# A change to a kernel

A Trainium2 kernel in raw Bass. Each change is traced through the code before it is run; then its result is given, and at the end why.

## The inputs

From the reference program:

~~~python
D_MODEL = 1024
BATCH = 1
SEQ = 1024
DEPTH = 2
N_POOL_LAYERS = DEPTH // 2
N_ATTN_LAYERS = DEPTH - N_POOL_LAYERS
POOL_WINDOWS = (2, 4, 8, 16)
N_POOL_GROUPS = len(POOL_WINDOWS)
POOL_GROUP_WIDTH = D_MODEL // N_POOL_GROUPS
HEAD_DIM = 64
N_HEADS = D_MODEL // HEAD_DIM
Q_BLOCK = 128
ATTN_SCALE = HEAD_DIM ** -0.5
NEG_BIG = -1e30
N_GROUPS = 4
EXPERTS_PER_GROUP = 4
N_EXPERTS = N_GROUPS * EXPERTS_PER_GROUP
TOP_K = 2
D_EXPERT = D_MODEL // 4
EPS = 1e-6
kernel_name = "yoco_pool_fox_hmoe_trunk"
_drawn_inputs = setup_inputs
def setup_inputs(seed: int = 0) -> dict:
    key = jax.random.key(seed)
    ks = jax.random.split(key, 21)
    f32 = jnp.float32
    D = D_MODEL
    HD_ALL = N_HEADS * HEAD_DIM
    GW = POOL_GROUP_WIDTH
    def nrm(k, shape, fan_in):
        return jax.random.normal(k, shape, f32) * fan_in ** -0.5
    def gain(k, shape):
        return 1.0 + 0.02 * jax.random.normal(k, shape, f32)
    return {
        "x": jax.random.normal(ks[0], (BATCH, SEQ, D), f32),
        "mix_norm": gain(ks[1], (DEPTH, D)),
        "ffn_norm": gain(ks[2], (DEPTH, D)),
        "pool_w": nrm(ks[3], (N_POOL_LAYERS, N_POOL_GROUPS, GW, GW), GW),
        "pool_scale": 0.5 + 0.05 * jax.random.normal(ks[4], (N_POOL_LAYERS, D), f32),
        "kv_norm": gain(ks[5], (D,)),
        "w_k": nrm(ks[6], (D, HD_ALL), D),
        "w_v": nrm(ks[7], (D, HD_ALL), D),
        "w_f": nrm(ks[8], (D, N_HEADS), D),
        "b_f": 2.0 + 0.5 * jax.random.normal(ks[9], (N_HEADS,), f32),
        "w_q": nrm(ks[10], (N_ATTN_LAYERS, D, HD_ALL), D),
        "w_o": nrm(ks[11], (N_ATTN_LAYERS, HD_ALL, D), HD_ALL),
        "router_g": nrm(ks[12], (DEPTH, D, N_GROUPS), D),
        "router_g_b": 0.01 * jax.random.normal(ks[13], (DEPTH, N_GROUPS), f32),
        "router_e": nrm(ks[14], (DEPTH, D, N_EXPERTS), D),
        "router_e_b": 0.01 * jax.random.normal(ks[15], (DEPTH, N_EXPERTS), f32),
        "w_gate": nrm(ks[16], (DEPTH, N_EXPERTS, D, D_EXPERT), D),
        "w_up": nrm(ks[17], (DEPTH, N_EXPERTS, D, D_EXPERT), D),
        "w_down": nrm(ks[18], (DEPTH, N_EXPERTS, D_EXPERT, D), D_EXPERT),
        "final_norm": gain(ks[19], (D,)),
    }
def setup_inputs(seed=0):
    import zlib
    import numpy as np
    out = dict(_drawn_inputs(seed))
    spreads = {}
    factors = {'kv_norm': 3.462, 'router_g_b': 4.47, 'router_e_b': 3.584, 'final_norm': 2.836}
    for name, (base, spread) in spreads.items():
        noise = np.random.default_rng([zlib.crc32(name.encode()), seed]).standard_normal(out[name].shape)
        drawn = base * np.exp(spread * noise) if base else spread * noise
        out[name] = __import__('jax').numpy.asarray(drawn.astype(out[name].dtype))
    for name, factor in factors.items():
        out[name] = (out[name] * factor).astype(out[name].dtype)
    return out
~~~

## The kernel

This version passes the check below. Parts that the changes do not touch are left out, as marked.

~~~python
import concourse.bass as bass
from concourse import mybir
F32 = mybir.dt.float32
F32R = mybir.dt.float32r
BF16 = mybir.dt.bfloat16
I32 = mybir.dt.int32
U32 = mybir.dt.uint32
ALU = mybir.AluOpType
ACT = mybir.ActivationFunctionType
AX = mybir.AxisListType
P = 128
S = 1024
D = 1024
T = S // P
K = D // P
HEADS, HD = 16, 64
# ... lines 17 to 19 left out
NE = G * E
FE = 256
KF = FE // P
TOPK = 2
BLOCKS = (TOPK * S + NE * (P - 1)) // P
# ... lines 25 to 28 left out
CH = 2048
# ... lines 30 to 32 left out
def trunk(nc, x, mix_norm, ffn_norm, pool_w, pool_scale, kv_norm, w_k, w_v, w_f, b_f, w_q, w_o,
          router_g, router_g_b, router_e, router_e_b, w_gate, w_up, w_down, final_norm, out):
    start = (nc.sbuf_base + 31) // 32 * 32
    REG = 32768
    R = [start, start + REG, start + 2 * REG]
    RAW0 = start + 3 * REG
    SPL0 = RAW0 + 6 * CH * 4
    SMALL0 = SPL0 + 6 * CH * 4
    small_at = [SMALL0]
    def at(name, shape, dtype, offset):
        return nc.alloc_sbuf_tensor_at(name, shape, dtype, offset=offset)
# ... lines 44 to 48 left out
    def small(name, shape, dtype=F32):
        t = at(name, shape, dtype, small_at[0])
        small_at[0] += size(shape, dtype)
        return t
# ... lines 53 to 60 left out
    w_hi = at("w_hi", [P, 3, CH], F32R, SPL0)
    w_lo = at("w_lo", [P, 3, CH], F32R, SPL0 + 3 * CH * 4)
    ident = small("ident", [P, P])
    ones = small("ones", [P, P])
    before = small("before", [P, P])
    upto = small("upto", [P, P])
# ... lines 67 to 69 left out
    stage = small("stage", [P, 4, 512], F32R)
    sumsq = small("sumsq", [P, T])
    inv = small("inv", [P, T])
    halfneg = small("halfneg", [P, T])
    gain_kv = small("gain_kv", [P, K])
    gain_q = small("gain_q", [P, K])
# ... lines 76 to 82 stand in the diff
    idx_now = small("idx_now", [P, 2], I32)
    idle = small("idle", [P, 1])
    limit = nc.sbuf_usable_end
    assert small_at[0] <= limit, small_at[0] - limit
    h0 = at("h0", [P, T, D], F32, R[0])
    h1 = at("h1", [P, T, D], F32, R[2])
    pool_x = at("pool_x", [P, T, D], F32, R[1])
    (band, band0, band_prev, dT_hi, dT_lo, gain_bc0, scale_bc, idx_row) = pack([
        ("band", [P, 4, P], F32), ("band0", [P, 4, P], F32), ("band_prev", [P, 4, P], F32),
# ... lines 92 to 97 stand in the diff
        m = {}
        def put(specs, offset, lim):
            for (name, shape, dtype), t in zip(specs, pack([(f"{n}_{L}", s, d) for n, s, d in specs], offset, lim)):
# ... lines 101 to 118 stand in the diff
    io4 = small("io4", [P, 4])
    thr = small("thr", [P, T])
    tokid = small("tokid", [P, T])
    assert small_at[0] <= limit, small_at[0] - limit
    hT_hi = at("hT_hi", [P, K, S], F32R, R[1])
    hT_lo = at("hT_lo", [P, K, S], F32R, R[2])
    (q1, q2, k1, k2) = pack([(n, [P, 2, S], F32R) for n in ("q1", "q2", "k1", "k2")], R[1], R[2])
    val = at("val", [P, T, D], F32, R[0])
    o_tok = at("o_tok", [P, T, D], F32, R[2])
    probs = at("probs", [P, 2, S], F32, RAW0 + 2 * CH * 4)
    probsT = at("probsT", [P, 2, S], F32, RAW0 + 3 * CH * 4)
# ... lines 130 to 136 stand in the diff
    ps = nc.alloc_psum_tensor("ps", [P, 8, 512], F32)
    def banks(a, n=1):
        return ps[:, a:a + n, :].rearrange("p b n -> p (b n)")
    xn_d = nc.dram_tensor("xn_d", [S, D], F32)
    y_d = nc.dram_tensor("y_d", [BLOCKS * P, D], F32)
    h_d = nc.dram_tensor("h_d", [S, D], F32)
# ... lines 143 to 146 left out
    def sem(name):
        return nc.alloc_semaphore(name=name)
    consts = sem("consts")
    x_in = [sem(f"x_in{t}") for t in range(T)]
    gains_in = sem("gains_in")
    loaded = [[sem(f"loaded{s}_{q}") for q in range(2)] for s in range(3)]
    hi_done = [sem(f"hi_done{s}") for s in range(3)]
    lo_done = [sem(f"lo_done{s}") for s in range(3)]
    used = [sem(f"used{s}") for s in range(3)]
# ... lines 156 to 158 left out
    sq_done = sem("sq_done")
    inv_done = sem("inv_done")
    dve_step = sem("dve_step")
    pool_step = sem("pool_step")
    act_step = sem("act_step")
    barrier = sem("barrier")
# ... lines 165 to 170 left out
    xn_done = sem("xn_done")
    xn_out = [sem("xn_out0"), sem("xn_out1")]
# ... lines 173 to 190 left out
    act_done = sem("act_done")
    aT_ps = sem("aT_ps")
    aT_hi_done = sem("aT_hi_done")
# ... lines 194 to 203 stand in the diff
    hT_lo_done = sem("hT_lo_done")
    wf_done = sem("wf_done")
# ... lines 206 to 212 stand in the diff
    ones_out = sem("ones_out")
    v_ps = sem("v_ps")
    v_done = sem("v_done")
# ... lines 216 to 237 left out
    PROJ = []
# ... lines 239 to 243 left out
    M_MOE1 = tuple(nxt)
# ... lines 245 to 249 left out
    def load(sp, s, m, par, parts, needed=None):
        sp_wait(sp, lo_done[s], m, -1)
        if needed is not None:
            sp.sem_inc(slot_free, 1)
# ... lines 254 to 266 left out
    def hi(act, s, m, par, gain=None):
        act.wait_ge(loaded[s][par], loaded_value(m, par))
        sp_wait(act, used[s], m, 0)
        src = raw[:, raw_slot(s, par), :]
        if gain is None:
            return act.activation(w_hi[:, s, :], src, ACT.Copy).then_inc(hi_done[s], 1)
        n = CH // K
        for k in range(K):
            ins = act.activation(w_hi[:, s, k * n:(k + 1) * n], src[:, k * n:(k + 1) * n], ACT.Copy,
                                 scale=gain[:, k:k + 1])
        ins.then_inc(hi_done[s], 1)
    def lo(dve, s, m, par, gain=None):
        dve.wait_ge(hi_done[s], m + 1)
        src = raw[:, raw_slot(s, par), :]
        if gain is None:
            return dve.tensor_tensor(w_lo[:, s, :], src, w_hi[:, s, :].bitcast(F32), ALU.subtract)\
                      .then_inc(lo_done[s], 1)
        n = CH // K
        for k in range(K):
            ins = dve.scalar_tensor_tensor(out=w_lo[:, s, k * n:(k + 1) * n], in0=src[:, k * n:(k + 1) * n],
                                           scalar=gain[:, k:k + 1],
                                           in1=w_hi[:, s, k * n:(k + 1) * n].bitcast(F32),
                                           op0=ALU.mult, op1=ALU.subtract)
        ins.then_inc(lo_done[s], 1)
    def three(pe, o, a_hi, a_lo, b_hi, b_lo, first, last):
        pe.matmul(o, a_hi, b_hi, start=first, stop=False)
        pe.matmul(o, a_hi, b_lo, start=False, stop=False)
        return pe.matmul(o, a_lo, b_hi, start=False, stop=last)
    n_barrier = {}
    def meet(eng, key):
        n_barrier[key] = n_barrier.get(key, 0) + 1
        eng.drain().then_inc(barrier, 1)
        eng.wait_ge(barrier, 4 * n_barrier[key])
# ... lines 300 to 322 left out
    def count(eng, *counts):
        eng.drain()
        for sems, n in counts:
            for sm in sems:
                eng.sem_inc(sm, n)
# ... lines 328 to 335 left out
    def bc(ap, shape):
        return ap.to_broadcast(shape)
    block = nc.Block()
    block.__enter__()
    def sp_moe(sp, L):
# ... lines 341 to 356 left out
        def store_y(b, par):
            sp.wait_ge(y_act, L * BLOCKS + b + 1)
            sp.dma_start(y_d[bass.ds(b * P, P), :], m["y"][:, par, :]).then_inc(y_out[par], 16)
# ... lines 360 to 364 left out
        def skip(b):
            for by_parity in loaded:
                for q in range(2):
                    sp.sem_inc(by_parity[q], 32)
            for q in range(2):
                sp.sem_inc(y_out[q], 16)
        def skip_last():
            sp.sem_inc(y_out[0], 32)
            sp.sem_inc(y_out[1], 16)
# ... lines 374 to 377 left out
    def proj_load(sp, i):
        w = (w_v, w_k, w_q[0], w_o[0])[i // 4]
        s, m = PROJ[i]
        c = i % 4
        src = w.rearrange("(p k) n -> p k n", k=K)[:, :, c * 256:(c + 1) * 256]
        load(sp, s, m, m % 2, [src[:, 0:4, :], src[:, 4:8, :]])
    @block.sync
    def _(sp):
        for t in range(T):
            sp.dma_start(h0[:, t, :], x[0, t * P:(t + 1) * P, :]).then_inc(x_in[t], 16)
            if t == 0:
                sp.dma_start(gain_bc0[:, :], mix_norm[0:1, :].partition_broadcast(P)).then_inc(gains_in, 16)
            if t == 2:
                pw = pool_w[0].rearrange("g (c p) d -> p g c d", p=P)
                for j in range(2):
                    dst = raw[:, 0, j * CH // 2:(j + 1) * CH // 2].rearrange("p (g c d) -> p g c d", g=2, c=2)
                    sp.dma_start(dst, pw[:, 2 * j:2 * j + 2, :, :]).then_inc(loaded[0][0], 16)
# ... lines 395 to 401 stand in the diff
        for L in range(2):
            m = moe_mem[L]
            sp.wait_ge(barrier, 4 * (1 if L == 0 else 4))
            for dst, src in ((m["gain"][:, :], ffn_norm[L:L + 1, :].partition_broadcast(P)),
                             (m["wr"][:, :, 0:G], router_g[L].rearrange("(p k) n -> p k n", k=K)),
                             (m["wr"][:, :, G:G + NE], router_e[L].rearrange("(p k) n -> p k n", k=K)),
                             (m["br"][:, 0:G], router_g_b[L:L + 1, :].partition_broadcast(P)),
                             (m["br"][:, G:G + NE], router_e_b[L:L + 1, :].partition_broadcast(P))):
                sp.dma_start(dst, src).then_inc(gains_in, 16)
# ... lines 411 to 432 stand in the diff
                for u in range(4):
                    n = 4 * c + u
                    i, par = n // 2 % 8, n % 2
                    half = n % 2
# ... lines 437 to 440 left out
                    sp.dma_start(full[2 * i:2 * i + 2, :, cols].rearrange("h d n -> (h d) n"),
                                 stage[:, 2 * par + jf, :].bitcast(F32)).then_inc(kq_out[par], 16)
                    for z in range(2):
                        sp.dma_start(aug[2 * i + z, 0:HD, cols],
                                     stage[HD * z:HD * z + HD, 2 * par + ja, :].bitcast(F32)).then_inc(kq_out[par], 16)
            proj_load(sp, 15)
            for q in range(2):
# ... lines 448 to 454 stand in the diff
                                 (q1[HD:P, par, :], ql_d[bass.ds(hd, 1), :, :]),
                                 (k1[0:HD, par, :], kh_d[bass.ds(hd, 1), :, :]),
                                 (k1[HD:P, par, :], kh_d[bass.ds(hd, 1), :, :]),
# ... lines 458 to 465 left out
                load_head(hd + 2, 0)
                sp.wait_ge(qk_ps, hd * T + 2 * T)
                load_head(hd + 3, 1)
# ... lines 469 to 475 stand in the diff
            sp.dma_start(out[0, t * P:(t + 1) * P, :], fin_out[:, t % 4, :]).then_inc(out_done[t % 4], 16)
        for q in range(4):
            sp.wait_ge(out_done[q], 16 * T // 4)
# ... lines 479 to 483 left out
    def rsqrt_tile(pool, t):
        n_inv[0] += 1
        pool.wait_ge(sq_done, n_inv[0])
        link(pool, "pool", pool.tensor_scalar(sumsq[:, t:t + 1], sumsq[:, t:t + 1], 1.0 / D, EPS, ALU.mult, ALU.add))
        pool.tensor_tensor(inv[:, t:t + 1], sumsq[:, t:t + 1], halfneg[:, t:t + 1], ALU.pow).then_inc(inv_done, 1)
    def pool_moe(pool, L):
# ... lines 490 to 495 left out
        def gather(b, par):
            if not isinstance(b, int) or b >= 2:
                pool.wait_ge(xT_ps, L * BLOCKS + b - 1)
            sp_wait(pool, idle_done, L * BLOCKS + b, 0)
            pool.tensor_copy(idx_now[:, par:par + 1], m["tok_i"][:, bass.ds(b, 1)]).then_inc(idx_done, 1)
            pool.wait_ge(idx_done, L * BLOCKS + b + 1)
            pool.tensor_tensor(idle[:, :], halfneg[:, 0:1], halfneg[:, 0:1], ALU.add).then_inc(idle_done, 1)
            pool.indirect_dma_start(
                out=m["xg"][:, par, :], out_offset=None, in_=xn_d[:, :],
                in_offset=bass.IndirectOffsetOnAxis(ap=idx_now[:, par:par + 1].bitcast(U32), axis=0),
# ... lines 506 to 508 left out
                gather(b + 1, 1 - par)
        gather(0, 0)
        blocks(pool, L, body, lambda b: count(pool, ((idx_done, idle_done), 2)), lambda: None,
# ... lines 512 to 525 stand in the diff
        pool.memset(ones[:, :], 1.0)
        pool.memset(ident[:, :], 0.0)
# ... lines 528 to 555 left out
        last.then_inc(consts, 1)
        for t in range(T):
# ... lines 558 to 572 stand in the diff
        N = L * BLOCKS
        h = (h0, h1)[L]
        for t in range(T):
            if t:
                act.wait_ge(sq_done, T * (1 + 2 * L) + t)
            act.activation(m["junk"][:, :], h[:, t, :], ACT.Square, accum_out=sumsq[:, t:t + 1]).then_inc(sq_done, 1)
# ... lines 579 to 581 left out
        for j in range(2):
            act.wait_ge(soft_in, 2 * L + j + 1)
            if j == 0:
                act.activation(m["t4"][:, :, :], m["t4"][:, :, :], ACT.Exp).then_inc(soft_out, 1)
            else:
                act.activation(m["e2"][:, :], m["e2"][:, :], ACT.Exp).then_inc(soft_out, 1)
        def xT_hi_(b, par):
            act.wait_ge(xT_ps, N + b + 1)
            if not isinstance(b, int) or b >= 2:
                act.wait_ge(used[1], base[1] + b - 1)
            act.activation(m["xT_hi"][:, par, :], banks(2, 2), ACT.Copy).then_inc(xT_hi_done, 1)
        def aT_hi_(b):
            act.wait_ge(aT_ps, N + b + 1)
            sp_wait(act, used[2], base[2] + b, 0)
            act.activation(m["aT_hi"][:, :], ps[:, 4, 0:FE], ACT.Copy).then_inc(aT_hi_done, 1)
        def y_copy(b, par):
            act.wait_ge(used[2], base[2] + b + 1)
            if not isinstance(b, int) or b >= 2:
                act.wait_ge(y_out[par], y_count(L, b, par))
            act.activation(m["y"][:, par, :], banks(5, 2), ACT.Copy).then_inc(y_act, 1)
        mask = fresh_mask(act, L)
        def body(b, par, first, last):
            def middle():
                act.wait_ge(used[1], base[1] + b + 1)
                if not first:
                    act.wait_ge(act_done, N + b)
                act.activation(m["silu"][:, :], ps[:, par, 0:FE], ACT.Silu).then_inc(silu_done, 1)
# ... lines 609 to 642 left out
    def router_T(act, m, L, t):
        act.wait_ge(rT_ps, T * L + t + 1)
        sp_wait(act, lg_ps, T * L + t, 0)
        act.activation(m["rT"][:, :], banks(2, 2) if t % 2 else banks(0, 2), ACT.Copy).then_inc(rT_done, 1)
    @block.scalar
    def _(act):
        act.dma_start(scale_bc[:, :], pool_scale[0:1, :].partition_broadcast(P)).then_inc(gains_in, 16)
        for t in range(T):
            act.wait_ge(x_in[t], 16)
            act.activation(pool_x[:, t, :], h0[:, t, :], ACT.Square, accum_out=sumsq[:, t:t + 1]).then_inc(sq_done, 1)
        act.wait_ge(pool_w_scaled, 1)
        act.activation(w_hi[:, 0, :], raw[:, 0, :], ACT.Copy).then_inc(hi_done[0], 1)
        for t in range(T):
            act.wait_ge(dT_ps, t + 1)
            if t >= 1:
                act.wait_ge(py_ps, t)
            act.activation(dT_hi[:, :, :].rearrange("p k n -> p (k n)"), banks(2 * (t % 2), 2), ACT.Copy)\
# ... lines 660 to 699 stand in the diff
            if n >= 2:
                act.wait_ge(kq_out[n % 2], 48 * (n // 2))
            elif n == 0:
                act.wait_ge(f_out, 128)
            scale = 1.0 if n < 16 else HD ** -0.5
            act.activation(stage[:, 2 * (n % 2), :], ps[:, n % 4, :], ACT.Copy, scale=scale).then_inc(kq_hi_done, 1)
# ... lines 706 to 710 left out
        def exp_(hd, i):
# ... lines 712 to 718 left out
            act.activation(probs[:, u, 0:n], banks(2 * u, 2)[:, 0:n], ACT.Exp, bias=neg_max[:, q:q + 1],
                           accum_out=row_sum[:, q:q + 1]).then_inc(exp_done, 1)
        def pT_late(hd, i):
            if ORDER[i] >= 4:
# ... lines 723 to 725 left out
                act.activation(probsT[:, i % 2, 512:512 + n], ps[:, 5, 0:n], ACT.Copy).then_inc(pT_act, 1)
# ... lines 727 to 734 left out
        act.wait_ge(lo_done[0], 36)
        act.wait_ge(lo_done[2], 35)
# ... lines 737 to 742 left out
        for t in range(T):
            act.wait_ge(oT_ps, t + 1)
            act.activation(oT_hi[:, :, t * P:(t + 1) * P], banks(2 * (t % 2), 2).rearrange("p (k n) -> p k n", k=K),
                           ACT.Copy).then_inc(oT_hi_done, 1)
# ... lines 747 to 758 stand in the diff
        h = (h0, h1)[L]
        dve.wait_ge(gains_in, 16 * (11 if L == 0 else 16))
        for t in range(T):
            dve.wait_ge(inv_done, T * (1 + 2 * L) + t + 1)
# ... lines 763 to 765 left out
            dve.scalar_tensor_tensor(out=m["xn"][:, t % 2, :], in0=h[:, t, :], scalar=inv[:, t:t + 1],
                                     in1=m["gain"][:, :], op0=ALU.mult, op1=ALU.mult).then_inc(xn_done, 1)
        def do(ins):
            link(dve, "dve", ins)
# ... lines 770 to 788 left out
        dve.sem_inc(soft_in, 1)
# ... lines 790 to 793 left out
        do(dve.scalar_tensor_tensor(out=m["es"][:, :, :], in0=m["o1"][:, :, :], scalar=3 * NEG, in1=m["es"][:, :, :],
                                    op0=ALU.mult, op1=ALU.add))
        first_max(m["es"][:, :, :], m["m2"], m["gi"], m["o2"][:, :, :])
        do(dve.tensor_tensor(m["e2"][:, :], m["m2"][:, :], m["m1"][:, :], ALU.subtract))
        dve.sem_inc(soft_in, 1)
# ... lines 799 to 805 left out
        dve.sem_inc(sel_done, 1)
# ... lines 807 to 824 left out
        do(dve.scalar_tensor_tensor(out=m["pf"][:, :, :], in0=bc(m["base"][:, :].unsqueeze(1), [P, T, NE]),
                                    scalar=float(P), in1=ps[:, 6, 0:P].rearrange("p (t e) -> p t e", t=T),
                                    op0=ALU.mult, op1=ALU.add))
# ... lines 828 to 835 stand in the diff
        do(dve.tensor_tensor(m["slot_of"][:, :, :], bc(iota_p[:, :].unsqueeze(1), [P, 2 * T, P]),
                             bc(m["part"][:, 0, :].unsqueeze(2), [P, 2 * T, P]), ALU.is_equal))
# ... lines 838 to 844 left out
        dve.tensor_copy(m["tok_i"][:, :], ps[:, 6, 256:256 + NB]).then_inc(tok_done, 1)
        def combine_weights():
            dve.wait_ge(soft_out, 2 * L + 1)
            do(dve.tensor_reduce(m["gw"][:, :], m["t4"][:, :, :], AX.X, ALU.add))
            do(dve.reciprocal(m["gw"][:, :], m["gw"][:, :]))
# ... lines 850 to 857 stand in the diff
               .then_inc(xT_lo_done, 1)
        def aT_lo_(b):
# ... lines 860 to 863 left out
        def body(b, par, first, last):
# ... lines 865 to 886 left out
            with dve.Else():
                count(dve, (lo_done[2:3], 1))
        def skip(b):
# ... lines 890 to 909 stand in the diff
            link(dve, "dve", ins)
        dve.wait_ge(consts, 1)
# ... lines 912 to 920 left out
        dve.wait_ge(gains_in, 16 * 6)
# ... lines 922 to 926 left out
        for t in range(T):
            dve.wait_ge(inv_done, t + 1)
            dve.scalar_tensor_tensor(out=pool_x[:, t, :], in0=h0[:, t, :], scalar=inv[:, t:t + 1],
                                     in1=gain_bc0[:, :], op0=ALU.mult, op1=ALU.mult).then_inc(poolx_done, 1)
        dve.wait_ge(hi_done[0], 1)
        dve.tensor_tensor(w_lo[:, 0, :], raw[:, 0, :], w_hi[:, 0, :].bitcast(F32), ALU.subtract).then_inc(lo_done[0], 1)
        for t in range(T):
            dve.wait_ge(dT_hi_done, t + 1)
            dve.tensor_tensor(dT_lo[:, :, :].rearrange("p k n -> p (k n)"), banks(2 * (t % 2), 2),
                              dT_hi[:, :, :].rearrange("p k n -> p (k n)").bitcast(F32), ALU.subtract)\
               .then_inc(dT_lo_done, 1)
# ... lines 938 to 973 stand in the diff
            dve.wait_ge(kq_hi_done, n + 1)
            scale = 1.0 if n < 16 else HD ** -0.5
# ... lines 976 to 990 left out
        def pT_early(hd, i):
            dve.wait_ge(pT_ps, hd * T + i + 1)
            n = min(ORDER[i] + 1, 4) * P
            dve.tensor_copy(probsT[:, i % 2, 0:n], ps[:, 4, 0:n]).then_inc(pT_dve, 1)
        def o_(hd, i):
# ... lines 996 to 999 left out
            dve.tensor_scalar(o_tok[:, ORDER[i], bass.ds(hd * HD, HD)], ps[:, 6 + u, 0:HD], row_inv[:, u:u + 1], None,
                              ALU.mult).then_inc(o_done, 1)
# ... lines 1002 to 1020 left out
        for t in range(T):
            dve.wait_ge(oT_hi_done, t + 1)
            dve.tensor_tensor(oT_lo[:, :, t * P:(t + 1) * P], banks(2 * (t % 2), 2).rearrange("p (k n) -> p k n", k=K),
                              oT_hi[:, :, t * P:(t + 1) * P].bitcast(F32), ALU.subtract).then_inc(oT_lo_done, 1)
        for c in range(4):
            if c == 1:
                lo(dve, *PROJ[15], PROJ[15][1] % 2)
            for t in range(T):
                n = T * c + t
                if c == 0:
                    dve.wait_ge(h_back[t], 16)
                dve.wait_ge(op_ps, n + 1)
# ... lines 1033 to 1047 stand in the diff
            ins = pe.transpose(dst[:, k * P:(k + 1) * P], src[:, k:n * P:n], ident[:, :])
        return ins
    def pe_moe(pe, L):
# ... lines 1051 to 1053 left out
        pe.wait_ge(gains_in, 16 * (11 if L == 0 else 16))
# ... lines 1055 to 1073 left out
        pe.matmul(ps[:, 6, P:P + NE], ones[:, :], m["cum"][:, T, :], start=True, stop=True).then_inc(rank_ps, 1)
# ... lines 1075 to 1083 left out
        def gate_up(b, par, s):
            pe.wait_ge(lo_done[s], base[s] + b + 1)
# ... lines 1086 to 1096 left out
            ins.then_inc(used[s], 1)
# ... lines 1098 to 1101 left out
        def down(b):
            pe.wait_ge(lo_done[2], base[2] + b + 1)
# ... lines 1104 to 1111 left out
            ins.then_inc(used[2], 1)
# ... lines 1113 to 1131 left out
    def _(pe):
# ... lines 1133 to 1147 left out
        for t in range(T):
# ... lines 1149 to 1151 left out
            if t == 0:
                pe.wait_ge(lo_done[0], 1)
# ... lines 1154 to 1160 left out
                                c == 0, c == 1)
            ins.then_inc(py_ps, 1)
            if t == T - 1:
# ... lines 1164 to 1214 stand in the diff
            for r in range(2):
                for half in range(2):
                    n = 4 * c + 2 * r + half
# ... lines 1218 to 1224 stand in the diff
                        ins = three(pe, ps[:, n % 4, :], w_hi[:, s, w], w_lo[:, s, w], hT_hi[:, k, tok],
                                    hT_lo[:, k, tok], k == 0, k == K - 1)
                    ins.then_inc(kq_ps, 1)
            pe.drain().then_inc(used[s], 1)
# ... lines 1229 to 1287 left out
        for c in range(4):
            s, mm = PROJ[12 + c]
            pe.wait_ge(lo_done[s], mm + 1)
            for t in range(T):
# ... lines 1292 to 1296 left out
                for k in range(K):
                    w = slice(k * 256, (k + 1) * 256)
                    ins = three(pe, ps[:, 4 + n % 4, 0:256], oT_hi[:, k, t * P:(t + 1) * P],
                                oT_lo[:, k, t * P:(t + 1) * P], w_hi[:, s, w], w_lo[:, s, w], k == 0, k == K - 1)
                ins.then_inc(op_ps, 1)
# ... lines 1302 to 1308 stand in the diff
def kernel(**inputs):
    import numpy as np
    import concourse.bacc as bacc
# ... lines 1312 to 1322 left out
~~~

## The check

Each version is built for the chip and then run in the instruction-level simulator with its race detector on. The run must end, and the outputs must be finite and agree with the reference within bounds. A version can fail by a data race, a semaphore race, a deadlock, NaN or inf, wrong values, a read of memory that it has not written, or a refusal by the build. The simulator fills memory that was never written with NaN and refuses most reads of bytes that still belong to an earlier tile. The race detector takes semaphore waits and drains, with what follows from them, as order. Queue order serves between TensorE's matmuls and transposes, except in the row-tile case below; on another engine it does not order a compute instruction's write after an earlier compute instruction's read, whatever the distance. It also counts as data races, when nothing orders them, two engines on one PSUM bank and 32-partition quadrant, reads included; two matmuls from different row tiles of one tiling mode into one bank and quadrant; and two Pool instructions in which different Q7 cores both read or both write the same 16 partitions, the cores being counted from each operand's start partition. A wait on an engine's compute instruction covers its earlier compute instructions. Most reads of SBUF or PSUM bytes last written under another tensor's name are refused, padding included.

## Change 1, to the kernel above

~~~diff
--- before.py
+++ after.py
@@ -76,7 +76,7 @@
     wf_raw = small("wf_raw", [P, K, HEADS])
     wf_hi = small("wf_hi", [P, K, HEADS], F32R)
     wf_lo = small("wf_lo", [P, K, HEADS], F32R)
-    bf_bc = small("bf_bc", [P, HEADS])
+    bf_col = small("bf_col", [P, 1])
     neg_max = small("neg_max", [P, 4])
     row_sum = small("row_sum", [P, 4])
     row_inv = small("row_inv", [P, 2])
@@ -92,6 +92,9 @@
         ("dT_hi", [P, K, P], F32R), ("dT_lo", [P, K, P], F32R),
         ("gain_bc0", [P, D], F32), ("scale_bc", [P, D], F32), ("idx_row", [P, P], F32)],
         R[2], R[2] + REG)
+    wt = small("wt", [P, 2, T])
+    pos_i = small("pos_i", [P, 2, T], I32)
+    yg = [at(f"yg{n}", [P, 2, D], F32, SPL0 + slot * CH * 4) for n, slot in enumerate((0, 2, 3, 5))]
     moe_mem = []
     for L in range(2):
         A, B = (R[1], R[2]) if L == 0 else (R[1], R[0])
@@ -101,18 +104,18 @@
                 m[name] = t
         put([("xn", [P, 2, D], F32), ("xg", [P, 2, D], F32), ("xT_hi", [P, 2, D], F32R),
              ("xT_lo", [P, 2, D], F32R)], A, A + REG)
-        put([("yg", [P, 4, D], F32), ("slot_of", [P, 2 * T, P], F32), ("junk", [P, D], F32)], A, A + REG)
+        put([("slot_of", [P, 2 * T, P], F32), ("junk", [P, D], F32)], A + 4 * D * 4, A + REG)
         put([("y", [P, 2, D], F32), ("gain", [P, D], F32), ("rT", [P, D], F32), ("act", [P, FE], F32),
              ("silu", [P, FE], F32), ("aT_hi", [P, FE], F32R), ("aT_lo", [P, FE], F32R),
              ("wr", [P, K, G + NE], F32), ("br", [P, G + NE], F32), ("lg", [P, T, G + NE], F32),
              ("gm", [P, T], F32), ("t4", [P, T, G], F32), ("gi", [P, T], F32), ("og", [P, T, G], F32),
              ("gw", [P, T], F32), ("t16", [P, T, NE], F32), ("es", [P, T, E], F32),
              ("m1", [P, T], F32), ("m2", [P, T], F32), ("o1", [P, T, E], F32), ("o2", [P, T, E], F32),
-             ("e2", [P, T], F32), ("wt", [P, 2, T], F32),
+             ("e2", [P, T], F32),
              ("s1", [P, T, NE], F32), ("s2", [P, T, NE], F32), ("sel", [P, T, NE], F32),
              ("cum", [P, T + 1, NE], F32), ("cmp", [P, NB * NE], F32), ("nb", [P, NE], F32),
              ("end", [P, NE], F32), ("base", [P, NE], F32), ("zero", [P, NE], F32), ("pf", [P, T, NE], F32),
-             ("pos", [P, 2, T], F32), ("pos_i", [P, 2, T], I32), ("part_i", [P, 2, 2 * T], I32),
+             ("pos", [P, 2, T], F32), ("part_i", [P, 2, 2 * T], I32),
              ("part", [P, 2, 2 * T], F32), ("blk_of", [P, 2 * T, NB], F32),
              ("tok_i", [P, NB], I32), ("tab", [P, 3, NB], F32), ("tab_i", [P, 3, NB], I32), ("bit", [P, NB], F32)], B, B + REG)
         moe_mem.append(m)
@@ -130,7 +133,8 @@
     oT_hi = at("oT_hi", [P, K, S], F32R, R[1])
     oT_lo = at("oT_lo", [P, K, S], F32R, R[0])
     xhat = at("xhat", [P, 2, D], F32, RAW0 + 2 * CH * 4)
-    zf = at("zf", [P, 3, T * HEADS], F32, RAW0 + 3 * CH * 4)
+    square = at("square", [P, D], F32, RAW0 + 3 * CH * 4)
+    zf = at("zf", [P, 2, S], F32, RAW0 + 3 * CH * 4)
     fin_gain = at("fin_gain", [P, D], F32, R[1])
     fin_out = at("fin_out", [P, 4, D], F32, R[1] + 4096)
     fin_junk = at("fin_junk", [P, D], F32, R[1] + 5 * 4096)
@@ -194,10 +198,10 @@
     aT_lo_done = sem("aT_lo_done")
     y_act = sem("y_act")
     y_out = [sem("y_out0"), sem("y_out1")]
-    y_back = [sem("y_back0"), sem("y_back1")]
+    y_back = [sem(f"y_back{q}") for q in range(4)]
     y_added = sem("y_added")
     xhat_done = sem("xhat_done")
-    h_spilled = sem("h_spilled")
+    h_spilled = [sem(f"h_spilled{t}") for t in range(T)]
     h_back = [sem(f"h_back{t}") for t in range(T)]
     hT_ps = sem("hT_ps")
     hT_hi_done = sem("hT_hi_done")
@@ -206,7 +210,6 @@
     z_ps = sem("z_ps")
     zf_dve = sem("zf_dve")
     zf_act = sem("zf_act")
-    f_ps = sem("f_ps")
     f_hi_done = sem("f_hi_done")
     f_lo_done = sem("f_lo_done")
     f_out = sem("f_out")
@@ -395,7 +398,7 @@
         sp.dma_start(gain_kv[:, :], kv_norm.rearrange("(p k) -> p k", k=K)).then_inc(gains_in, 16)
         sp.dma_start(gain_q[:, :], mix_norm[1].rearrange("(p k) -> p k", k=K)).then_inc(gains_in, 16)
         sp.dma_start(wf_raw[:, :, :], w_f.rearrange("(p k) n -> p k n", k=K)).then_inc(gains_in, 16)
-        sp.dma_start(bf_bc[:, :], b_f.unsqueeze(0).partition_broadcast(P)).then_inc(gains_in, 16)
+        sp.dma_start(bf_col[0:HEADS, :], b_f.unsqueeze(1)).then_inc(gains_in, 16)
         sp.wait_ge(consts, 1)
         sp.dma_start(y_d[LEAST * P:, :].rearrange("(p b) (c n) -> p (b c) n", p=P, n=P),
                      bc(ones[:, :].unsqueeze(1), [P, (BLOCKS - LEAST) * D // P, P])).then_inc(y_cleared, 16)
@@ -411,22 +414,24 @@
             sp_moe(sp, L)
             if L == 1:
                 break
-            for i in range(3):
-                proj_load(sp, i)
-            sp.wait_ge(y_added, T)
+            proj_load(sp, 0)
             for t in range(T):
-                sp.dma_start(h_d[t * P:(t + 1) * P, :], h0[:, t, :]).then_inc(h_spilled, 16)
-            proj_load(sp, 3)
+                sp.wait_ge(y_added, t + 1)
+                sp.dma_start(h_d[t * P:(t + 1) * P, :], h0[:, t, :]).then_inc(h_spilled[t], 16)
+                if t in (3, 5, 7):
+                    proj_load(sp, (t - 1) // 2)
             for d, row in ((q2_d, HD), (q2_d, HD + 1), (k2_d, HD + 2), (k2_d, HD + 3)):
                 sp.dma_start(d[:, row, :].rearrange("h (c n) -> h c n", n=P),
                              ones[0:HEADS, :].unsqueeze(1).to_broadcast([HEADS, S // P, P]))\
                   .then_inc(ones_out, 16)
+            sp.wait_ge(hT_ps, T)
+            proj_load(sp, 4)
             for half in range(2):
                 cols = slice(512 * half, 512 * half + 512)
                 sp.wait_ge(f_lo_done, half + 1)
                 for row, j, d in ((66, 0, q2_d), (67, 1, q2_d), (64, 2, k2_d), (65, 3, k2_d)):
                     sp.dma_start(d[:, row, cols], stage[0:HEADS, j, :].bitcast(F32)).then_inc(f_out, 16)
-            for i in range(4, 7):
+            for i in range(5, 7):
                 proj_load(sp, i)
             for c in range(8):
                 proj_load(sp, 7 + c)
@@ -448,7 +453,6 @@
                 sp.wait_ge(kq_out[q], 48 * 16)
             sp.wait_ge(f_out, 128)
             sp.wait_ge(ones_out, 64)
-            sp.wait_ge(h_spilled, 16 * T)
             sp.wait_ge(barrier, 4 * 2)
             def load_head(hd, par):
                 for dst, src in ((q1[0:HD, par, :], q2_d[bass.ds(hd, 1), 0:HD, :]),
@@ -469,7 +473,7 @@
             for t in range(T):
                 sp.wait_ge(oT_ps, t + 1)
                 sp.dma_start(h1[:, t, :], h_d[t * P:(t + 1) * P, :]).then_inc(h_back[t], 16)
-        sp.wait_ge(barrier, 4 * 5)
+        sp.wait_ge(used[1], M_MOE1[1] + BLOCKS)
         sp.dma_start(fin_gain[:, :], final_norm.unsqueeze(0).partition_broadcast(P)).then_inc(gains_in, 16)
         for t in range(T):
             sp.wait_ge(fin_done, t + 1)
@@ -512,14 +516,20 @@
                lambda: count(pool, ((idx_done, idle_done), 1)))
         pool.wait_ge(y_out[0], 16 * 16 * (L + 1))
         pool.wait_ge(y_out[1], 16 * 15 * (L + 1))
-        for t in range(T):
-            if t >= 2:
-                pool.wait_ge(y_added, T * L + t - 1)
+        def gather_y(t):
+            if t >= 4:
+                pool.wait_ge(y_added, T * L + t - 3)
             for j in range(2):
                 pool.indirect_dma_start(
-                    out=m["yg"][:, 2 * (t % 2) + j, :], out_offset=None, in_=y_d[:, :],
-                    in_offset=bass.IndirectOffsetOnAxis(ap=m["pos_i"][:, j, t:t + 1].bitcast(U32), axis=0),
-                ).then_inc(y_back[t % 2], 16)
+                    out=yg[t % 4][:, j, :], out_offset=None, in_=y_d[:, :],
+                    in_offset=bass.IndirectOffsetOnAxis(ap=pos_i[:, j, t:t + 1].bitcast(U32), axis=0),
+                ).then_inc(y_back[t % 4], 16)
+        for t in range(4):
+            gather_y(t)
+        for t in range(T):
+            if t + 4 < T:
+                gather_y(t + 4)
+            rsqrt_tile(pool, t)
     @block.gpsimd
     def _(pool):
         pool.memset(halfneg[:, :], -0.5)
@@ -558,15 +568,10 @@
             rsqrt_tile(pool, t)
         meet(pool, "pool")
         pool_moe(pool, 0)
-        for t in range(T):
-            rsqrt_tile(pool, t)
         meet(pool, "pool")
         meet(pool, "pool")
         meet(pool, "pool")
         pool_moe(pool, 1)
-        meet(pool, "pool")
-        for t in range(T):
-            rsqrt_tile(pool, t)
     def act_moe(act, L):
         m = moe_mem[L]
         base = M_MOE[L]
@@ -660,40 +665,61 @@
                .then_inc(dT_hi_done, 1)
         meet(act, "act")
         act_moe(act, 0)
-        for t in range(T):
-            act.wait_ge(y_added, t + 1)
+        hi(act, *PROJ[0], PROJ[0][1] % 2, gain_kv)
+        for t in range(T + 2):
+            if t < T:
+                act.wait_ge(y_added, t + 1)
+                if t:
+                    act.wait_ge(sq_done, 2 * T + t)
+                act.activation(square[:, :], h0[:, t, :], ACT.Square, accum_out=sumsq[:, t:t + 1])\
+                   .then_inc(sq_done, 1)
+            if 1 <= t <= T:
+                if t >= 3:
+                    act.wait_ge(hT_ps, t - 2)
+                act.wait_ge(inv_done, 2 * T + t)
+                act.activation(xhat[:, (t - 1) % 2, :], h0[:, t - 1, :], ACT.Copy, scale=inv[:, t - 1:t])\
+                   .then_inc(xhat_done, 1)
             if t >= 2:
                 act.wait_ge(hT_ps, t - 1)
-            act.activation(xhat[:, t % 2, :], h0[:, t, :], ACT.Square, accum_out=sumsq[:, t:t + 1]).then_inc(sq_done, 1)
-            act.wait_ge(inv_done, 2 * T + t + 1)
-            act.wait_ge(sq_done, 2 * T + t + 1)
-            act.activation(xhat[:, t % 2, :], h0[:, t, :], ACT.Copy, scale=inv[:, t:t + 1]).then_inc(xhat_done, 1)
-            act.wait_ge(hT_ps, t + 1)
-            act.wait_ge(y_added, T)
-            act.activation(hT_hi[:, :, t * P:(t + 1) * P], banks(2 * (t % 2), 2).rearrange("p (k n) -> p k n", k=K),
-                           ACT.Copy).then_inc(hT_hi_done, 1)
+                act.activation(hT_hi[:, :, (t - 2) * P:(t - 1) * P],
+                               banks(2 * (t % 2), 2).rearrange("p (k n) -> p k n", k=K), ACT.Copy)\
+                   .then_inc(hT_hi_done, 1)
+        def v_copy(c, t):
+            n = T * c + t
+            act.wait_ge(v_ps, n + 1)
+            if c == 0:
+                act.wait_ge(h_spilled[t], 16)
+                act.wait_ge(xhat_done, t + 1)
+            act.activation(val[:, t, c * 256:(c + 1) * 256], ps[:, 4 + n % 4, 0:256], ACT.Copy).then_inc(v_done, 1)
+        for t in range(4):
+            v_copy(0, t)
+        act.wait_ge(y_added, T)
+        hi(act, *PROJ[1], PROJ[1][1] % 2, gain_kv)
+        for t in range(4, T):
+            v_copy(0, t)
         act.wait_ge(gains_in, 16 * 11)
         for k in range(K):
             act.activation(wf_hi[:, k, :], wf_raw[:, k, :], ACT.Copy, scale=gain_kv[:, k:k + 1]).then_inc(wf_done, 1)
-        for i in range(3):
-            hi(act, *PROJ[i], PROJ[i][1] % 2, gain_kv)
+        hi(act, *PROJ[2], PROJ[2][1] % 2, gain_kv)
+        hi(act, *PROJ[3], PROJ[3][1] % 2, gain_kv)
         act.wait_ge(zf_dve, 1)
-        act.activation(zf[:, 1, :], zf[:, 1, :], ACT.Exp, scale=-1.0).then_inc(zf_act, 1)
+        act.activation(zf[0:HEADS, 1, :], zf[0:HEADS, 1, :], ACT.Exp, scale=-1.0).then_inc(zf_act, 1)
         act.wait_ge(zf_act, 1)
-        act.activation(zf[:, 1, :], zf[:, 1, :], ACT.Ln, bias=1.0).then_inc(zf_act, 1)
-        act.wait_ge(h_spilled, 16 * T)
-        for c in range(4):
+        act.activation(zf[0:HEADS, 1, :], zf[0:HEADS, 1, :], ACT.Ln, bias=1.0).then_inc(zf_act, 1)
+        for t in range(T):
+            v_copy(1, t)
+        hi(act, *PROJ[4], PROJ[4][1] % 2, gain_kv)
+        for half in range(2):
+            act.wait_ge(zf_dve, 2)
+            if half:
+                act.wait_ge(f_out, 64)
+                act.wait_ge(f_lo_done, 1)
+            act.activation(stage[0:HEADS, 0, :], zf[0:HEADS, 0, 512 * half:512 * half + 512], ACT.Copy)\
+               .then_inc(f_hi_done, 1)
+        for c in range(2, 4):
             for t in range(T):
-                n = T * c + t
-                act.wait_ge(v_ps, n + 1)
-                act.activation(val[:, t, c * 256:(c + 1) * 256], ps[:, n % 4, 0:256], ACT.Copy).then_inc(v_done, 1)
+                v_copy(c, t)
             hi(act, *PROJ[c + 3], PROJ[c + 3][1] % 2, gain_kv)
-            if c == 0:
-                for half in range(2):
-                    act.wait_ge(f_ps, 1)
-                    if half:
-                        act.wait_ge(f_out, 64)
-                    act.activation(stage[0:HEADS, 0, :], ps[0:HEADS, 6 + half, :], ACT.Copy).then_inc(f_hi_done, 1)
         hi_next = 7
         for n in range(32):
             act.wait_ge(kq_ps, n + 1)
@@ -747,12 +773,12 @@
         hi(act, *PROJ[15], PROJ[15][1] % 2)
         meet(act, "act")
         act_moe(act, 1)
-        meet(act, "act")
-        for t in range(T):
+        for t in range(T):
+            act.wait_ge(y_added, T + t + 1)
             if t:
                 act.wait_ge(sq_done, 4 * T + t)
             act.activation(fin_junk[:, :], h1[:, t, :], ACT.Square, accum_out=sumsq[:, t:t + 1]).then_inc(sq_done, 1)
-    def dve_moe(dve, L):
+    def dve_moe(dve, L, follow):
         m = moe_mem[L]
         base = M_MOE[L]
         N = L * BLOCKS
@@ -828,8 +854,8 @@
         for j, s_ in enumerate(("s1", "s2")):
             do(dve.tensor_tensor(m["t16"][:, :, :], m["pf"][:, :, :], m[s_][:, :, :], ALU.mult))
             do(dve.tensor_reduce(m["pos"][:, j, :], m["t16"][:, :, :], AX.X, ALU.add))
-        do(dve.tensor_copy(m["pos_i"][:, :, :], m["pos"][:, :, :]))
-        flat_i = m["pos_i"][:, :, :].rearrange("p j t -> p (j t)")
+        do(dve.tensor_copy(pos_i[:, :, :], m["pos"][:, :, :]))
+        flat_i = pos_i[:, :, :].rearrange("p j t -> p (j t)")
         do(dve.tensor_scalar(m["part_i"][:, 0, :], flat_i, P - 1, None, ALU.bitwise_and))
         do(dve.tensor_scalar(m["part_i"][:, 1, :], flat_i, 7, None, ALU.arith_shift_right))
         do(dve.tensor_copy(m["part"][:, :, :], m["part_i"][:, :, :]))
@@ -850,8 +876,8 @@
             dve.wait_ge(soft_out, 2 * L + 2)
             do(dve.tensor_scalar(m["m1"][:, :], m["e2"][:, :], 1.0, None, ALU.add))
             do(dve.reciprocal(m["m1"][:, :], m["m1"][:, :]))
-            do(dve.tensor_tensor(m["wt"][:, 0, :], m["m1"][:, :], m["gw"][:, :], ALU.mult))
-            do(dve.tensor_tensor(m["wt"][:, 1, :], m["wt"][:, 0, :], m["e2"][:, :], ALU.mult))
+            do(dve.tensor_tensor(wt[:, 0, :], m["m1"][:, :], m["gw"][:, :], ALU.mult))
+            do(dve.tensor_tensor(wt[:, 1, :], wt[:, 0, :], m["e2"][:, :], ALU.mult))
         def xT_lo_(b, par):
             dve.wait_ge(xT_hi_done, N + b + 1)
             dve.tensor_tensor(m["xT_lo"][:, par, :], banks(2, 2), m["xT_hi"][:, par, :].bitcast(F32), ALU.subtract)\
@@ -890,20 +916,23 @@
             count(dve, ((aT_lo_done, xT_lo_done, *lo_done, act_done), 2))
         def skip_last():
             count(dve, ((xT_lo_done, *lo_done[0:2]), 1), ((lo_done[2], act_done), 2), ((aT_lo_done,), 3))
+        combine_weights()
         lo(dve, 0, base[0], base[0] % 2)
         lo(dve, 1, base[1], base[1] % 2)
         xT_lo_(0, 0)
         blocks(dve, L, body, skip, lambda: aT_lo_(BLOCKS - 1), skip_last)
-        combine_weights()
-        for t in range(T):
-            dve.wait_ge(y_back[t % 2], 128 * L + 32 * (t // 2 + 1))
+        if L == 0:
+            lo(dve, *PROJ[0], PROJ[0][1] % 2, gain_kv)
+        for t in range(T):
+            dve.wait_ge(y_back[t % 4], 64 * L + 32 * (t // 4 + 1))
             for j in range(2):
-                ins = dve.scalar_tensor_tensor(out=h[:, t, :], in0=m["yg"][:, 2 * (t % 2) + j, :],
-                                               scalar=m["wt"][:, j, t:t + 1], in1=h[:, t, :],
+                ins = dve.scalar_tensor_tensor(out=h[:, t, :], in0=yg[t % 4][:, j, :],
+                                               scalar=wt[:, j, t:t + 1], in1=h[:, t, :],
                                                op0=ALU.mult, op1=ALU.add)
                 if j == 0:
                     do(ins)
             ins.then_inc(y_added, 1)
+            follow(t)
     @block.vector
     def _(dve):
         def do(ins):
@@ -938,36 +967,40 @@
             dve.wait_ge(py_ps, t + 1)
             dve.tensor_tensor(h0[:, t, :], h0[:, t, :], banks(4 + 2 * (t % 2), 2), ALU.add).then_inc(h_done, 1)
         meet(dve, "dve")
-        dve_moe(dve, 0)
-        for t in range(T):
+        def hT_lo_(t):
             dve.wait_ge(hT_hi_done, t + 1)
             dve.tensor_tensor(hT_lo[:, :, t * P:(t + 1) * P], banks(2 * (t % 2), 2).rearrange("p (k n) -> p k n", k=K),
                               hT_hi[:, :, t * P:(t + 1) * P].bitcast(F32), ALU.subtract).then_inc(hT_lo_done, 1)
+        dve_moe(dve, 0, lambda t: hT_lo_(t - 3) if t >= 3 else None)
+        for t in range(T - 3, T):
+            hT_lo_(t)
+        lo(dve, *PROJ[1], PROJ[1][1] % 2, gain_kv)
         for k in range(K):
             dve.wait_ge(wf_done, K)
             dve.scalar_tensor_tensor(out=wf_lo[:, k, :], in0=wf_raw[:, k, :], scalar=gain_kv[:, k:k + 1],
                                      in1=wf_hi[:, k, :].bitcast(F32), op0=ALU.mult, op1=ALU.subtract)\
                .then_inc(wf_done, 1)
-        for i in range(3):
-            lo(dve, *PROJ[i], PROJ[i][1] % 2, gain_kv)
+        lo(dve, *PROJ[2], PROJ[2][1] % 2, gain_kv)
+        lo(dve, *PROJ[3], PROJ[3][1] % 2, gain_kv)
         dve.wait_ge(z_ps, 1)
-        zt = "p (t n) -> p t n"
-        do(dve.tensor_tensor(zf[:, 0, :].rearrange(zt, t=T), ps[:, 4, 0:P].rearrange(zt, t=T),
-                             bc(bf_bc[:, :].unsqueeze(1), [P, T, HEADS]), ALU.add))
-        do(dve.tensor_scalar(zf[:, 2, :], zf[:, 0, :], 0.0, None, ALU.min))
-        dve.scalar_tensor_tensor(out=zf[:, 1, :], in0=zf[:, 0, :], scalar=-1.0, in1=zf[:, 0, :],
-                                 op0=ALU.mult, op1=ALU.max).then_inc(zf_dve, 1)
+        z, lf, ln_ = banks(0, 2)[0:HEADS, :], zf[0:HEADS, 0, :], zf[0:HEADS, 1, :]
+        do(dve.tensor_scalar(lf, z, bf_col[0:HEADS, :], None, ALU.add))
+        do(dve.scalar_tensor_tensor(out=ln_, in0=lf, scalar=-1.0, in1=lf, op0=ALU.mult, op1=ALU.max))
+        dve.sem_inc(zf_dve, 1)
+        do(dve.tensor_scalar(lf, lf, 0.0, None, ALU.min))
         dve.wait_ge(zf_act, 2)
-        dve.tensor_tensor(zf[:, 0, :], zf[:, 2, :], zf[:, 1, :], ALU.subtract).then_inc(zf_dve, 1)
-        lo(dve, *PROJ[3], PROJ[3][1] % 2, gain_kv)
+        dve.tensor_tensor_scan(lf, lf, ln_, 0.0, ALU.add, ALU.subtract).then_inc(zf_dve, 1)
+        lo(dve, *PROJ[4], PROJ[4][1] % 2, gain_kv)
         for half in range(2):
             dve.wait_ge(f_hi_done, half + 1)
-            do(dve.tensor_tensor(stage[0:HEADS, 1, :], ps[0:HEADS, 6 + half, :],
+            if half:
+                dve.wait_ge(f_out, 64)
+            do(dve.tensor_tensor(stage[0:HEADS, 1, :], lf[:, 512 * half:512 * half + 512],
                                  stage[0:HEADS, 0, :].bitcast(F32), ALU.subtract))
             do(dve.tensor_scalar(stage[0:HEADS, 2, :], stage[0:HEADS, 0, :].bitcast(F32), -1.0, None, ALU.mult))
             dve.tensor_scalar(stage[0:HEADS, 3, :], stage[0:HEADS, 1, :].bitcast(F32), -1.0, None, ALU.mult)\
                .then_inc(f_lo_done, 1)
-        for i in range(4, 7):
+        for i in range(5, 7):
             lo(dve, *PROJ[i], PROJ[i][1] % 2, gain_kv)
         lo_next = 7
         for n in range(32):
@@ -1033,15 +1066,16 @@
                 hv = h1[:, t, c * 256:(c + 1) * 256]
                 dve.tensor_tensor(hv, hv, ps[:, 4 + n % 4, 0:256], ALU.add).then_inc(op_done, 1)
         meet(dve, "dve")
-        dve_moe(dve, 1)
-        meet(dve, "dve")
-        dve.wait_ge(gains_in, 16 * 17)
-        for t in range(T):
+        def final(t):
             dve.wait_ge(inv_done, 4 * T + t + 1)
+            if t == 0:
+                dve.wait_ge(gains_in, 16 * 17)
             if t >= 4:
                 dve.wait_ge(out_done[t % 4], 16)
             dve.scalar_tensor_tensor(out=fin_out[:, t % 4, :], in0=h1[:, t, :], scalar=inv[:, t:t + 1],
                                      in1=fin_gain[:, :], op0=ALU.mult, op1=ALU.mult).then_inc(fin_done, 1)
+        dve_moe(dve, 1, lambda t: final(t - 1) if t else None)
+        final(T - 1)
     def transposes(pe, src, bank, n):
         dst = banks(bank, 2) if n * P > 512 else ps[:, bank, :]
         for k in range(n):
@@ -1164,51 +1198,41 @@
                 pe.drain().then_inc(used[0], 1)
         meet(pe, "pe")
         pe_moe(pe, 0)
-        for t in range(T):
-            pe.wait_ge(xhat_done, t + 1)
-            if t >= 2:
-                pe.wait_ge(hT_lo_done, t - 1)
-            transposes(pe, xhat[:, t % 2, :], 2 * (t % 2), K).then_inc(hT_ps, 1)
-        pe.wait_ge(hT_lo_done, T)
+        def v_tile(c, t):
+            s, mm = PROJ[c]
+            n = T * c + t
+            if n >= 4:
+                pe.wait_ge(v_done, n - 3)
+            for k in range(K):
+                w = slice(k * 256, (k + 1) * 256)
+                ins = three(pe, ps[:, 4 + n % 4, 0:256], hT_hi[:, k, t * P:(t + 1) * P],
+                            hT_lo[:, k, t * P:(t + 1) * P], w_hi[:, s, w], w_lo[:, s, w], k == 0, k == K - 1)
+            ins.then_inc(v_ps, 1)
+        for t in range(T + 3):
+            if t < T:
+                pe.wait_ge(xhat_done, t + 1)
+                if t >= 2:
+                    pe.wait_ge(hT_lo_done, t - 1)
+                transposes(pe, xhat[:, t % 2, :], 2 * (t % 2), K).then_inc(hT_ps, 1)
+            if t == 3:
+                pe.wait_ge(lo_done[PROJ[0][0]], PROJ[0][1] + 1)
+            if t >= 3:
+                pe.wait_ge(hT_lo_done, t - 2)
+                v_tile(0, t - 3)
+        pe.drain().then_inc(used[PROJ[0][0]], 1)
         pe.wait_ge(wf_done, 2 * K)
-        for t in range(T):
+        for half in range(2):
+            tok = slice(512 * half, 512 * half + 512)
             for k in range(K):
-                ins = three(pe, ps[:, 4, t * HEADS:(t + 1) * HEADS], hT_hi[:, k, t * P:(t + 1) * P],
-                            hT_lo[:, k, t * P:(t + 1) * P], wf_hi[:, k, :], wf_lo[:, k, :], k == 0, k == K - 1)
+                ins = three(pe, ps[0:HEADS, half, :], wf_hi[:, k, :], wf_lo[:, k, :], hT_hi[:, k, tok],
+                            hT_lo[:, k, tok], k == 0, k == K - 1)
         ins.then_inc(z_ps, 1)
-        def v_tiles(c):
+        for c in range(1, 4):
             s, mm = PROJ[c]
             pe.wait_ge(lo_done[s], mm + 1)
             for t in range(T):
-                n = T * c + t
-                if n >= 4:
-                    pe.wait_ge(v_done, n - 3)
-                for k in range(K):
-                    w = slice(k * 256, (k + 1) * 256)
-                    ins = three(pe, ps[:, n % 4, 0:256], hT_hi[:, k, t * P:(t + 1) * P], hT_lo[:, k, t * P:(t + 1) * P],
-                                w_hi[:, s, w], w_lo[:, s, w], k == 0, k == K - 1)
-                ins.then_inc(v_ps, 1)
+                v_tile(c, t)
             pe.drain().then_inc(used[s], 1)
-        v_tiles(0)
-        pe.wait_ge(zf_dve, 2)
-        for half in range(2):
-            o = ps[0:HEADS, 6 + half, :]
-            for j in range(4 * half + 4):
-                lf = zf[:, 0, j * HEADS:(j + 1) * HEADS]
-                first = max(0, j - 4 * half)
-                if j >= 4 * half:
-                    pe.matmul(o[:, first * P:(first + 1) * P], lf, upto[:, :], start=(j == 0), stop=False,
-                              skip_group_check=True)
-                    for c in range(first + 1, 4):
-                        pe.matmul(o[:, c * P:(c + 1) * P], lf, ones[:, :], start=False, stop=False,
-                                  skip_group_check=True)
-                else:
-                    for c in range(4):
-                        pe.matmul(o[:, c * P:(c + 1) * P], lf, ones[:, :], start=(j == 0 and c == 0), stop=False,
-                                  skip_group_check=True)
-        pe.drain().then_inc(f_ps, 1)
-        for c in range(1, 4):
-            v_tiles(c)
         for c in range(8):
             s, mm = PROJ[4 + c]
             pe.wait_ge(lo_done[s], mm + 1)
@@ -1218,7 +1242,7 @@
                     if n >= 4:
                         pe.wait_ge(kq_lo_done, n - 3)
                     elif n == 0:
-                        pe.wait_ge(v_done, 4 * T)
+                        pe.wait_ge(zf_dve, 1)
                     for k in range(K):
                         w = slice(k * 256 + r * P, k * 256 + (r + 1) * P)
                         tok = slice(512 * half, 512 * half + 512)
@@ -1302,7 +1326,6 @@
             pe.drain().then_inc(used[s], 1)
         meet(pe, "pe")
         pe_moe(pe, 1)
-        meet(pe, "pe")
     block.__exit__(None, None, None)
 _INS = ['x', 'mix_norm', 'ffn_norm', 'pool_w', 'pool_scale', 'kv_norm', 'w_k', 'w_v', 'w_f', 'b_f', 'w_q', 'w_o',
         'router_g', 'router_g_b', 'router_e', 'router_e_b', 'w_gate', 'w_up', 'w_down', 'final_norm']
~~~

### Trace

1. Hunks in order.
- `bf_bc` [P,16] becomes `bf_col` [P,1]. `wt` and `pos_i` leave the MoE region for `small`. `yg` becomes four [P,2,D] tensors over split slots 0, 2, 3, 5. `slot_of`/`junk` are placed at `A + 4*D*4`.
- `square` is added and `zf` becomes [P,2,S], both at raw slot 3. `y_back` gets 4 semaphores, `h_spilled` 8, and `f_ps` goes.
- SP: per-tile spill, interleaved `proj_load`, load 4 after `hT_ps` T, `barrier 4*5` replaced by `used[1]`.
- Pool: `gather_y` four ahead, `rsqrt_tile` inside `pool_moe`.
- ACT: pipelined square/xhat/hT_hi, `v_copy` in banks 4-7, forget gate from `zf`.
- DVE: `combine_weights` before the blocks, `follow`, gate by a scan.
- PE: `v_tile` interleaved with transposes, z in banks 0-1, last `meet` removed.

2. Layout. Each yg holds 2*1024*4 = 8192 bytes, exactly one CH slot; slots 0 and 3 are w_hi[0]/w_lo[0], 2 and 5 are w_hi[2]/w_lo[2]. The old yg took 16384 bytes, so slot_of keeps its offset and junk ends at 28672. `small` grows by about a hundred bytes; the total cannot be formed.

3. Does a gather overwrite weights still in use? The printed `y_out` waits precede `gather_y(0)`. A y store follows `y_act`, which follows `used[2]`, and PE's `lo_done` waits put the DVE reads earlier. PE's gate matmuls for that block come before its down matmuls. That orders the reuse for both layers.

4. y_back. Per layer each semaphore gets 2 tiles * 2 DMAs * 16 = 64. The wait is 64L+32(t//4+1): 32 at t=0, 64 at t=4, 128 at L=1, t=7. Gather 4 waits `y_added` ≥ 1, so tile 0's two DMAs have landed and been consumed before it starts: no foreign increment can meet the first wait.

5. Reused regions. hT_hi lands in R[1] and hT_lo in R[2] while later tiles are still combined. The combine now reads only yg, wt and h0; the gathers read pos_i. None is in R[1] or R[2]. The y buffers in R[2] were stored before `y_out` reached its count.

6. `combine_weights` moved up needs `soft_out` 2L+2. ACT posts it from two Exps after `soft_in`, both raised earlier by DVE, and before ACT's block work, so no cycle. In `lo`/`hi` of PROJ[0], is gain_kv loaded for ACT, whose own `gains_in` wait comes later? PE waits 16*11 at the start of pe_moe and ACT waits `rT_ps` after it. The total is 2+4+5 = 11 loads, so the wait means all of them.

7. The pipeline by hand.
- DVE at t=3 runs `hT_lo_(0)` and waits `hT_hi_done` 1. ACT iteration 2 needs `y_added` 3, `inv_done` 2T+2, `hT_ps` 1. Pool's rsqrt(1) follows gather 5, which waits `y_added` 2. All available.
- DVE at t=7 waits `hT_hi_done` 5, from ACT iteration 6: `y_added` 7, `hT_ps` 5. PE iteration 4 needs `xhat_done` 5 and `hT_lo_done` 3, the latter from DVE t=5.
- PE iteration 7 transposes tile 7 first, so `hT_ps` is 8, then v_tile(0,4) waits `v_done` 1. ACT's iterations 8 and 9 need `hT_ps` 7 and 8, then v_copy(0,0) runs. No cycle.
- xhat at ACT t=3 rewrites half 0 after `hT_ps` 1. sq_done runs 2T+t; n_inv stays in the order T, 2T, 3T, 4T, 5T.

8. val over h0. v_copy(0,t) waits `h_spilled[t]` and `xhat_done` t+1, covering the DMA read, the square and xhat. The spill itself waits `y_added` t+1. The read-back into h1 lost SP's h_spilled wait, but ACT waited on all eight before its `meet`, and SP waits `barrier, 4 * 2`.

9. Split slots. PROJ[1] and PROJ[2] overwrite yg space only after ACT's `y_added, T`. The PROJ list is left out; yg avoiding slot 1 fits PROJ[0] and PROJ[3] there. PROJ[3] waits `used[1]`, raised after v column block 0, before DVE needs it for z. hi(PROJ[4]) comes after v_copy(1,·), so its predecessor's `used` arrives.

10. Raw slots. xhat sits in raw 2, square and zf in raw 3. Is PROJ[4], loaded at `hT_ps` T but before `f_lo_done` 2, on raw 2? The `probs` waits 36 on lo_done[0] and 35 on lo_done[2] suggest raw 2 is slot 2 even parity and raw 3 slot 0 odd parity. With slots cycling 1, 2, 0, PROJ[4] takes raw 2 and PROJ[5] raw 3, the latter after both `f_lo_done`. The deciding lines are left out.

11. PSUM. Transposes use banks 0-3, v uses 4-7. z writes banks 0-1 after `hT_lo_done` 8, so ACT and DVE are finished there. kq n=0 rewrites bank 0 after `zf_dve` 1, which follows the `do` that read z. v tile n waits `v_done` n-3. Each z half starts its own bank.

12. Gate values. z is [16,1024] with features in the same (p k) order. bf_col[0:16] is a per-partition scalar, DMA-written. lf = min(z,0), ln_ = ln(1+exp(-|z|)); the scan gives state + lf - ln_, the cumulative log-sigmoid. The Trainium skill does not say the scan's operand order; data0 with op0, then data1 with op1, is the one that fits. Only partitions 0-15 are read, all written as zf.

13. Stage. Half 1 on ACT waits `f_out` 64 and `f_lo_done` 1; DVE waits `f_out` 64. Half 1's DMAs start only after `f_lo_done` 2, so 64 is unambiguous.

14. The tail. All four engines lose one meet. fin_gain covers xn, whose DMA reads precede the gathers; `used[1]` at M_MOE1[1]+31 follows them. DVE waits `gains_in` 272 before final(0). final(t-1) needs inv from pool, whose gather t+3 waits `y_added` T+t, already reached. final(4) waits out_done[0], posted after fin_done 1. fin_junk and fin_out follow `y_added`, by which time the MoE reads are done.

15. No fault is forecast from the printed lines. The riskiest access is the gather into yg over weights, closed by the `y_out` waits on one side and ACT's `y_added, T` on the other. The residual risk is PROJ[4]'s raw slot against zf.

Verdict before the run: it passes the check (chance of passing: 84 in 100).

### Result

The version passed the check.

## Why change 1 passed

A near version failed with a data race:

~~~text
RaceCondition: Single-core race (core 0)
WRITE(slot_of_0_95) without proper synchronization with prior op READ(xn_0_91) that updates xn_out0 to 64, but this WRITE only waited on xn_out0 >= 48. The prior op is SDMA packets on HWDGE queue of SP (qSPDynamicHW) engines 0,1,2,3,4,5,6,7,8,9,10,11,12,13,14,15 (#27 on engine 0).
Prior Instruction I-243 :  SP DMACopy wait:S[xn_done]>=7 out=[dt.float32@xn_d_set+786432:[[1024, 128], [1, 1024]]] in=[dt.float32@xn_0_91_set:[[2048, 128], [1, 1024]]] queue=qSPDynamicHW mode=Copy oob_is_err=True cce_op=AluOpType.bypass single_packet=False ant_dge_precooked=True  update:S[xn_out0]+=16
[cut]
~~~

From that version to this one:

~~~diff
--- before.py
+++ after.py
@@ -105,5 +105,5 @@
         put([("xn", [P, 2, D], F32), ("xg", [P, 2, D], F32), ("xT_hi", [P, 2, D], F32R),
              ("xT_lo", [P, 2, D], F32R)], A, A + REG)
-        put([("slot_of", [P, 2 * T, P], F32), ("junk", [P, D], F32)], A, A + REG)
+        put([("slot_of", [P, 2 * T, P], F32), ("junk", [P, D], F32)], A + 4 * D * 4, A + REG)
         put([("y", [P, 2, D], F32), ("gain", [P, D], F32), ("rT", [P, D], F32), ("act", [P, FE], F32),
              ("silu", [P, FE], F32), ("aT_hi", [P, FE], F32R), ("aT_lo", [P, FE], F32R),
@@ -425,4 +425,6 @@
                              ones[0:HEADS, :].unsqueeze(1).to_broadcast([HEADS, S // P, P]))\
                   .then_inc(ones_out, 16)
+            sp.wait_ge(hT_ps, T)
+            proj_load(sp, 4)
             for half in range(2):
                 cols = slice(512 * half, 512 * half + 512)
@@ -430,5 +432,5 @@
                 for row, j, d in ((66, 0, q2_d), (67, 1, q2_d), (64, 2, k2_d), (65, 3, k2_d)):
                     sp.dma_start(d[:, row, cols], stage[0:HEADS, j, :].bitcast(F32)).then_inc(f_out, 16)
-            for i in range(4, 7):
+            for i in range(5, 7):
                 proj_load(sp, i)
             for c in range(8):
~~~

The near version broke in the region holding `slot_of`. Once `yg` leaves it, nothing pushes `slot_of` up any more. It is [P, 16, 128] F32, 8192 bytes, exactly the size of `xn`. The near version placed it at `A`, on top of `xn`.

Its message names the pair: DVE's write of `slot_of_0_95` against I-243, SP's store of `xn_0_91`. That store waits `xn_done` ≥ 7 and writes `xn_d` at 786432 = 6*128*1024, so it is the t=6 tile. It raises `xn_out0` to 64, while the `slot_of` write had waited only for 48. The message names one count that would order this pair: the store's own completion count, 64.

This version puts it at `A + 4 * D * 4`, byte 16384, over `xT_hi`, where the old 16384-byte `yg` had left it. No `xn` store reads those bytes.

The near version also left load 4 behind `sp.wait_ge(f_lo_done, half + 1)`. ACT runs `hi(act, *PROJ[4], ...)`, which waits on that load, before the copies that raise `f_hi_done`, and DVE raises `f_lo_done` only after those. That is a cycle in the code (not run; the race stopped the run first). `sp.wait_ge(hT_ps, T)` followed by `proj_load(sp, 4)` removes it.

On a chip. No chip run of this version is shown, and a pass in the simulator leaves that open.

The trace in hindsight. The forecast was right. Step 2 comes closest to the deciding fact: the old `yg` took 16384 bytes, so `slot_of` keeps its offset, and `junk` ends at 16384 + 8192 + 4096 = 28672. It does not say that the offset keeps `slot_of` off `xn` while the t=6 store is in flight. Step 10 tests the moved load 4 for raw-slot overlap, but not the cycle that its position avoids.

Steps 9 and 10 rested on the left-out `PROJ` list and slot rules, and step 12 on a guess about the scan's operand order. The pass shows no fault there in the simulator's run; it does not show the slot numbers themselves. The counts in steps 4, 7 and 14 recompute correctly.

To carry over. When a tensor is removed from the front of a packed region, recompute the offsets of those packed after it and check each against DMA reads still in flight there. When a load is moved, check that no wait before it depends on work that the consuming engine does only after its own wait on that load.
